# Forming the Strassen weight sums of the feed-forward pair units on the vector engine instead of GpSimd

A Trainium2 kernel in raw Bass, reviewed for correctness before it was run.

## The reference

~~~python
import math
import jax, jax.numpy as jnp
from jax import lax
import numpy as np
D_MODEL = 1024
BATCH = 1
SEQ = 1024
DEPTH = 2
N_A = DEPTH // 2
N_B = DEPTH - N_A
HEAD_DIM = 64
N_MAIN_HEADS = 12
D_MAIN = N_MAIN_HEADS * HEAD_DIM
N_MEM_HEADS = 4
D_MEMH = N_MEM_HEADS * HEAD_DIM
D_MIX = D_MAIN + D_MEMH
MEM_LEN = 256
D_DECAY_LORA = 64
D_AAA_LORA = 64
D_GATE_LORA = 160
D_SHIFT = 3 * D_MAIN + D_DECAY_LORA + D_AAA_LORA + D_GATE_LORA
D_IN_A = D_SHIFT + D_MEMH
D_IN_B = 2 * D_MAIN + D_MEMH
D_KV = 2 * D_MAIN + N_MAIN_HEADS
D_FF = 256 * (-(-8 * D_MODEL // (3 * 256)))
BLOCK_Q = 128
RMS_EPS = 1e-6
GN_EPS = 64e-5
ATTN_SCALE = HEAD_DIM ** -0.5
NEG_INF = -1e30
kernel_name = "rwkv7_fox_yoco_memory_hybrid"
def rms_norm(x, g, eps=RMS_EPS):
    xf = x.astype(jnp.float32)
    y = xf * lax.rsqrt(jnp.mean(xf * xf, axis=-1, keepdims=True) + eps)
    return (y * g.astype(jnp.float32)).astype(x.dtype)
def token_shift(u):
    return jnp.pad(u[:, :-1], ((0, 0), (1, 0), (0, 0)))
def split_heads(u, n):
    return u.reshape(u.shape[:-1] + (n, HEAD_DIM))
def swiglu(h, w_gate_up, w_down):
    gu = h @ w_gate_up
    return (jax.nn.silu(gu[..., :D_FF]) * gu[..., D_FF:]) @ w_down
def memory_attention(q_cols, mem, mem_norm_g, w_mem_kv, q_gain, k_gain):
    bsz, t = q_cols.shape[:2]
    q = rms_norm(split_heads(q_cols, N_MEM_HEADS), q_gain)
    kv = rms_norm(mem, mem_norm_g) @ w_mem_kv
    k = rms_norm(split_heads(kv[..., :D_MEMH], N_MEM_HEADS), k_gain)
    v = split_heads(kv[..., D_MEMH:], N_MEM_HEADS)
    s = jnp.einsum('bthd,bmhd->bhtm', q, k).astype(jnp.float32) * ATTN_SCALE
    p = jax.nn.softmax(s, axis=-1).astype(v.dtype)
    o = jnp.einsum('bhtm,bmhd->bthd', p, v)
    return o.reshape(bsz, t, D_MEMH)
def rwkv7_time_mix(u, mu, w0, w_up, a0, a_up, g_up, k_k, k_a, r_k, lnx_g, lnx_b):
    bsz, t = u.shape[:2]
    f32 = jnp.float32
    us = u + (token_shift(u) - u) * mu
    o = 0
    r = us[..., o:o + D_MAIN]; o += D_MAIN
    k = us[..., o:o + D_MAIN]; o += D_MAIN
    v = us[..., o:o + D_MAIN]; o += D_MAIN
    wd = us[..., o:o + D_DECAY_LORA]; o += D_DECAY_LORA
    ad = us[..., o:o + D_AAA_LORA]; o += D_AAA_LORA
    gd = us[..., o:o + D_GATE_LORA]
    w_log = -jax.nn.softplus(-(w0 + jnp.tanh(wd) @ w_up)) - 0.5
    decay = jnp.exp(-jnp.exp(w_log.astype(f32)))
    a = jax.nn.sigmoid(a0 + ad @ a_up)
    g = jax.nn.sigmoid(gd) @ g_up
    kk = split_heads((k * k_k).astype(f32), N_MAIN_HEADS)
    kk = kk * lax.rsqrt(jnp.maximum(jnp.sum(kk * kk, -1, keepdims=True), 1e-24))
    k = k * (1 + (a - 1) * k_a)
    rh, wh, kh, vh, ah = (split_heads(z.astype(f32), N_MAIN_HEADS) for z in (r, decay, k, v, a))
    def step(state, inp):
        r_t, w_t, k_t, v_t, kk_t, a_t = inp
        sa = jnp.einsum('bhvk,bhk->bhv', state, -kk_t)
        state = (state * w_t[:, :, None, :]
                 + sa[..., None] * (kk_t * a_t)[:, :, None, :]
                 + v_t[..., None] * k_t[:, :, None, :])
        return state, jnp.einsum('bhvk,bhk->bhv', state, r_t)
    xs = tuple(jnp.moveaxis(z, 1, 0) for z in (rh, wh, kh, vh, kk, ah))
    s0 = jnp.zeros((bsz, N_MAIN_HEADS, HEAD_DIM, HEAD_DIM), f32)
    _, y = lax.scan(step, s0, xs)
    y = jnp.moveaxis(y, 0, 1)
    mean = jnp.mean(y, -1, keepdims=True)
    var = jnp.mean(jnp.square(y - mean), -1, keepdims=True)
    yn = ((y - mean) * lax.rsqrt(var + GN_EPS)).reshape(bsz, t, D_MAIN)
    yn = yn * lnx_g.astype(f32) + lnx_b.astype(f32)
    bonus = jnp.sum(rh * kh * r_k.astype(f32), -1, keepdims=True) * vh
    out = (yn + bonus.reshape(bsz, t, D_MAIN)) * g.astype(f32)
    return out.astype(u.dtype)
def shared_kv(h, kv_norm_g, w_kv, b_f, k_gain):
    kvf = rms_norm(h, kv_norm_g) @ w_kv
    k = rms_norm(split_heads(kvf[..., :D_MAIN], N_MAIN_HEADS), k_gain)
    v = split_heads(kvf[..., D_MAIN:2 * D_MAIN], N_MAIN_HEADS)
    log_f = jax.nn.log_sigmoid((kvf[..., 2 * D_MAIN:] + b_f).astype(jnp.float32))
    c = jnp.cumsum(log_f, axis=1)
    return k, v, c
def forgetting_attention(q, k, v, c):
    t = q.shape[1]
    c_h = jnp.transpose(c, (0, 2, 1))
    outs = []
    for blk in range(t // BLOCK_Q):
        q0 = blk * BLOCK_Q
        q1 = q0 + BLOCK_Q
        s = jnp.einsum('bqhd,bkhd->bhqk', q[:, q0:q1], k[:, :q1]).astype(jnp.float32) * ATTN_SCALE
        s = s + c_h[:, :, q0:q1, None] - c_h[:, :, None, :q1]
        causal = jnp.arange(q1)[None, :] <= (q0 + jnp.arange(BLOCK_Q))[:, None]
        s = jnp.where(causal, s, NEG_INF)
        p = jax.nn.softmax(s, axis=-1).astype(v.dtype)
        outs.append(jnp.einsum('bhqk,bkhd->bqhd', p, v[:, :q1]))
    return jnp.concatenate(outs, axis=1)
def setup_inputs(seed: int = 0) -> dict:
    key = jax.random.key(seed)
    ks = iter(jax.random.split(key, 40))
    f32 = jnp.float32
    def nrm(shape, scale):
        return jax.random.normal(next(ks), shape, f32) * scale
    def gain(shape):
        return 1.0 + nrm(shape, 0.02)
    d = D_MODEL
    return {
        "x": nrm((BATCH, SEQ, d), 1.0),
        "mem": nrm((BATCH, MEM_LEN, d), 1.0),
        "mix_norm": gain((DEPTH, d)),
        "w_out": nrm((DEPTH, D_MIX, d), 0.5 * D_MIX ** -0.5),
        "mem_norm": gain((DEPTH, d)),
        "w_mem_kv": nrm((DEPTH, d, 2 * D_MEMH), d ** -0.5),
        "mem_q_gain": gain((DEPTH, HEAD_DIM)),
        "mem_k_gain": gain((DEPTH, HEAD_DIM)),
        "ffn_norm": gain((DEPTH, d)),
        "w_gate_up": nrm((DEPTH, d, 2 * D_FF), d ** -0.5),
        "w_down": nrm((DEPTH, D_FF, d), 0.5 * D_FF ** -0.5),
        "a_w_in": nrm((N_A, d, D_IN_A), d ** -0.5),
        "a_mu": jax.random.uniform(next(ks), (N_A, D_SHIFT), f32),
        "a_w0": nrm((N_A, D_MAIN), 0.5),
        "a_w_up": nrm((N_A, D_DECAY_LORA, D_MAIN), 0.1),
        "a_a0": nrm((N_A, D_MAIN), 0.5),
        "a_a_up": nrm((N_A, D_AAA_LORA, D_MAIN), 0.5 * D_AAA_LORA ** -0.5),
        "a_g_up": nrm((N_A, D_GATE_LORA, D_MAIN), D_GATE_LORA ** -0.5),
        "a_k_k": 0.85 + nrm((N_A, D_MAIN), 0.05),
        "a_k_a": 1.0 + nrm((N_A, D_MAIN), 0.05),
        "a_r_k": nrm((N_A, N_MAIN_HEADS, HEAD_DIM), 0.1),
        "a_lnx_g": gain((N_A, D_MAIN)),
        "a_lnx_b": nrm((N_A, D_MAIN), 0.02),
        "kv_norm": gain((d,)),
        "w_kv": nrm((d, D_KV), d ** -0.5),
        "b_f": 2.0 + nrm((N_MAIN_HEADS,), 0.5),
        "k_gain": gain((HEAD_DIM,)),
        "b_w_in": nrm((N_B, d, D_IN_B), d ** -0.5),
        "b_q_gain": gain((N_B, HEAD_DIM)),
    }
def reference(x, mem, mix_norm, w_out, mem_norm, w_mem_kv, mem_q_gain, mem_k_gain,
              ffn_norm, w_gate_up, w_down, a_w_in, a_mu, a_w0, a_w_up, a_a0, a_a_up,
              a_g_up, a_k_k, a_k_a, a_r_k, a_lnx_g, a_lnx_b, kv_norm, w_kv, b_f, k_gain,
              b_w_in, b_q_gain):
    bsz, t = x.shape[:2]
    def merge_and_ffn(x, l, main_out, mem_cols):
        mem_out = memory_attention(mem_cols, mem, mem_norm[l], w_mem_kv[l], mem_q_gain[l], mem_k_gain[l])
        x = x + jnp.concatenate([main_out, mem_out], axis=-1) @ w_out[l]
        return x + swiglu(rms_norm(x, ffn_norm[l]), w_gate_up[l], w_down[l])
    for i in range(N_A):
        l = i
        u = rms_norm(x, mix_norm[l]) @ a_w_in[i]
        main = rwkv7_time_mix(u[..., :D_SHIFT], a_mu[i], a_w0[i], a_w_up[i], a_a0[i], a_a_up[i],
                              a_g_up[i], a_k_k[i], a_k_a[i], a_r_k[i], a_lnx_g[i], a_lnx_b[i])
        x = merge_and_ffn(x, l, main, u[..., D_SHIFT:])
    k_sh, v_sh, c_sh = shared_kv(x, kv_norm, w_kv, b_f, k_gain)
    for j in range(N_B):
        l = N_A + j
        u = rms_norm(x, mix_norm[l]) @ b_w_in[j]
        q = rms_norm(split_heads(u[..., :D_MAIN], N_MAIN_HEADS), b_q_gain[j])
        o = forgetting_attention(q, k_sh, v_sh, c_sh).reshape(bsz, t, D_MAIN)
        main = o * jax.nn.sigmoid(u[..., D_MAIN:2 * D_MAIN])
        x = merge_and_ffn(x, l, main, u[..., 2 * D_MAIN:])
    return x
_drawn_inputs = setup_inputs
def setup_inputs(seed=0):
    import zlib
    import numpy as np
    out = dict(_drawn_inputs(seed))
    spreads = {}
    factors = {'mix_norm': 5.516,
     'mem_norm': 27.988,
     'mem_q_gain': 27.265,
     'mem_k_gain': 28.731,
     'ffn_norm': 20.93,
     'a_k_k': 64.0,
     'a_k_a': 3.89,
     'a_lnx_g': 64.0,
     'a_lnx_b': 64.0,
     'kv_norm': 50.464,
     'k_gain': 155.452,
     'b_q_gain': 51.049,
     'a_w0': 2.811,
     'a_w_up': 3.545,
     'b_f': 9.479}
    for name, (base, spread) in spreads.items():
        noise = np.random.default_rng([zlib.crc32(name.encode()), seed]).standard_normal(out[name].shape)
        drawn = base * np.exp(spread * noise) if base else spread * noise
        out[name] = __import__('jax').numpy.asarray(drawn.astype(out[name].dtype))
    for name, factor in factors.items():
        out[name] = (out[name] * factor).astype(out[name].dtype)
    return out
~~~

## The kernel before

This version passed the check below.

Parts that the change does not touch are left out, as marked.

~~~python
from contextlib import ExitStack
from collections import namedtuple
import math
import numpy as np
import concourse.bass as bass
from concourse import mybir
ALU = mybir.AluOpType
ACT = mybir.ActivationFunctionType
F32 = mybir.dt.float32
F32R = mybir.dt.float32r
AX_X = mybir.AxisListType.X
P = 128
D = 1024
KT = D // P
T = 1024
TT = T // P
HALF = 512
M = 256
HD = 64
D_MAIN = 768
PAIRS = D_MAIN // P
MEM_PAIRS = 2
D_FF = 2816
FT = D_FF // P
FF_GROUPS = [6, 6, 5, 5]
D_SHIFT = 2592
C = 64
RMS_EPS = 1e-6
GN_EPS = 64e-5
DECAY = math.exp(-0.5)
SCALE = HD ** -0.5
RAW = 4
RING = 7
HK = KT // 2
B_PLAN = [("gate" if PAIRS <= c < 2 * PAIRS else "head", c) for c in [6, 7, 0, 1, 2, 3, 4, 5, 12, 13, 8, 9, 10, 11]]
KV_PLAN = [("vt", 6), ("vt", 7)] + [("keys", c) for c in range(PAIRS)] + [("vt", c) for c in range(8, 12)] + [("f", 12)]
LEVELS = 5
FF_ORDER = [4, 5, 6, 7, 0, 1, 2, 3]
Unit = namedtuple("Unit", "kind strips sizes first pair")
def shape_constants():
    i = np.arange(P)
# ... lines 42 to 68 left out
class Program:
# ... lines 70 to 74 left out
    def sem(self, name):
        s = self.nc.alloc_semaphore(f"{self.phase}_{name}")
# ... lines 77 to 90 left out
    def phase_over(self):
        numbers = sorted(s.num for s in self.taken)
        first = 0
        for i in range(1, len(numbers) + 1):
            if i == len(numbers) or numbers[i] != numbers[i - 1] + 1:
                self.nc.gpsimd.sem_clear(range(numbers[first], numbers[i - 1] + 1))
                first = i
        for s in self.cleared:
            self.nc.release_semaphore(s)
# ... lines 100 to 107 left out
    def sb(self, ctx, name, shape, dt=F32):
        return ctx.enter_context(self.nc.sbuf_tensor(name, shape, dt))
    def strip(self, w, row0, tiles, col0, cols=P):
        return (w[row0:row0 + tiles * P, col0:col0 + cols].rearrange("(k p) c -> p k c", p=P), tiles, cols)
    def list_units(self):
        i = self.ins
        self.strips, self.units, self.block_at = [], [], []
        self.first = {}
        self.pairs = 0
        def mark(name):
            self.first[name] = len(self.units)
        def unit(kind, *sources):
            first = len(self.block_at)
            tiles = sources[0][1]
            sizes = [HK] * 7 if kind == "pair" else [(tiles + 1) // 2, tiles // 2]
            at = len(self.strips)
            for source in sources:
                self.strips.append((*source, first + len(sizes)))
            self.block_at += [(len(self.units), b) for b in range(len(sizes))]
            self.units.append(Unit(kind, list(range(at, len(self.strips))), sizes, first, self.pairs))
            self.pairs += kind == "pair"
        mark("in_a")
        self.a_plan = []
# ... lines 131 to 142 left out
        for l in range(2):
# ... lines 144 to 155 left out
            for f in range(FT):
# ... lines 157 to 160 left out
                else:
                    unit("pair", gate, up)
            mark(f"down{l}")
            f0 = 0
            for n in FF_GROUPS:
                for c in FF_ORDER:
                    unit("plain", self.strip(i["w_down"][l], f0 * P, n, c * P))
                f0 += n
        mark("end")
        self.plain_upto = [0]
        for u, _ in self.block_at:
            self.plain_upto.append(self.plain_upto[-1] + (self.units[u].kind == "plain"))
        self.raw_upto = 0
        self.block_upto = 0
    def first_block(self, u):
        return self.units[u].first if u < len(self.units) else len(self.block_at)
    def done(self, u):
        return self.first_block(u + 1)
    def loads_after(self, block):
        return [s for s in range(self.raw_upto, len(self.strips)) if s < RAW or self.strips[s - RAW][3] <= block]
    def load_strip(self, sp, s):
        src, tiles, cols, _ = self.strips[s]
        if s >= RAW:
            sp.wait_ge(self.w_lo, self.strips[s - RAW][3])
        sp.dma_start(self.raw[:, s % RAW, 0:tiles, 0:cols], src).then_inc(self.w_raw[s % RAW], 16)
    def raw_wait(self, engine, s):
        engine.wait_ge(self.w_raw[s % RAW], 16 * (s // RAW + 1))
    def block_source(self, j):
        u, b = self.block_at[j]
        unit = self.units[u]
        first = self.raw[:, unit.strips[0] % RAW]
        if unit.kind == "plain":
            k = b * unit.sizes[0]
            return first[:, k:k + unit.sizes[b], :]
        second = self.raw[:, unit.strips[1] % RAW]
        return (first[:, 0:HK, :], first[:, HK:KT, :], self.s2[:], second[:, 0:HK, :],
                first[:, 0:HK, :], first[:, HK:KT, :], second[:, HK:KT, :])[b]
    def split_block(self, pool, j):
        nc = self.nc
        u, b = self.block_at[j]
        unit = self.units[u]
        n, r = unit.sizes[b], j % RING
        source = self.block_source(j)
        if unit.kind == "plain":
            if b == 0:
                self.raw_wait(pool, unit.strips[0])
            if j >= RING:
                pool.wait_ge(self.block_done, j - RING + 1)
            nc.gpsimd.tensor_copy(self.whi[:, r, 0:n, :], source).then_inc(self.w_hi, 1)
            pool.wait_ge(self.w_hi, self.plain_upto[j + 1])
        else:
            a11, a12, s2, s1, s3, s4, a22 = (self.block_source(unit.first + i) for i in range(7))
            formed = 4 * unit.pair
            if b == 0:
                for s in unit.strips:
                    self.raw_wait(pool, s)
                pool.wait_ge(self.w_lo, j)
                nc.gpsimd.tensor_tensor(s1, s1, a22, ALU.add).then_inc(self.w_sum, 1)
                pool.wait_ge(self.w_sum, formed + 1)
                nc.gpsimd.tensor_tensor(s2, s1, a11, ALU.subtract).then_inc(self.w_sum, 1)
            if b == 2:
                pool.wait_ge(self.w_sum, formed + 2)
                pool.wait_ge(self.w_lo, j)
                nc.gpsimd.tensor_tensor(s3, s2, a22, ALU.subtract).then_inc(self.w_sum, 1)
                nc.gpsimd.tensor_tensor(s4, s4, s2, ALU.subtract).then_inc(self.w_sum, 1)
            pool.wait_ge(self.w_cast, j + 1 - self.plain_upto[j])
        nc.gpsimd.tensor_tensor(self.wlo[:, r, 0:n, :], source, self.whi[:, r, 0:n, :].bitcast(F32), ALU.subtract).then_inc(self.w_lo, 1)
    def cast_block(self, act, j):
        u, b = self.block_at[j]
        unit = self.units[u]
        if b in (0, 1, 6):
            self.raw_wait(act, unit.strips[b // 6])
        else:
            act.wait_ge(self.w_sum, 4 * unit.pair + (None, None, 2, 1, 3, 4)[b])
        if j >= RING:
            act.wait_ge(self.block_done, j - RING + 1)
        self.nc.scalar.activation(self.whi[:, j % RING, :, :], self.block_source(j), ACT.Copy).then_inc(self.w_cast, 1)
    def plain_gemm(self, pe, u, banks, operand, kind="fm", width=T, before_k=None):
        nc = self.nc
        unit = self.units[u]
        bank = self.ps
        mm = None
        tiles = sum(unit.sizes)
        n = min(width, HALF)
        parts = width // n
        if kind == "fm":
            k = 0
            for b, size in enumerate(unit.sizes):
                j = unit.first + b
                pe.wait_ge(self.w_lo, j + 1)
                for i in range(size):
                    if before_k is not None:
                        before_k(k)
                    for a, w in enumerate((self.whi, self.wlo)):
                        for lo in range(2 - a):
                            for part in range(parts):
                                mm = nc.tensor.matmul(bank[:, banks + part, 0:n], w[:, j % RING, i, :], operand(lo, k, part),
                                                      start=(k == 0 and a == 0 and lo == 0), stop=(k == tiles - 1 and a == 1))
                    k += 1
                mm.then_inc(self.block_done, 1)
        else:
            pe.wait_ge(self.w_lo, unit.first + 2)
            for t in range(width // P):
                o = bank[:, banks + t // 4, (t % 4) * P:(t % 4 + 1) * P]
                for k in range(tiles):
                    r, i = (unit.first + k // HK) % RING, k % HK
                    for lo in range(2):
                        for w in (self.whi, self.wlo)[:2 - lo]:
                            mm = nc.tensor.matmul(o, operand(lo, k, 0)[:, t * P:(t + 1) * P], w[:, r, i, :],
                                                  start=(k == 0 and lo == 0 and w is self.whi), stop=(k == tiles - 1 and lo == 1))
            mm.then_inc(self.block_done, 2)
    def halves(self, hi, lo, width=T):
        n = min(width, HALF)
        return lambda which, k, part: (hi, lo)[which][:, k, part * n:(part + 1) * n]
    def product(self, pe, j, bank, block, start, stop):
        pe.wait_ge(self.w_lo, j + 1)
        r = j % RING
        for k in range(HK):
# ... lines 279 to 284 left out
    def build(self):
        nc, ctx = self.nc, self.ctx
        with ctx:
# ... lines 288 to 292 left out
            self.ps = ctx.enter_context(nc.psum_tensor("ps", [P, 8, HALF], F32))
            dram = lambda name, shape: nc.dram_tensor(name, shape, F32, kind="Internal").ap()
# ... lines 295 to 301 left out
            self.w_raw = [ctx.enter_context(nc.semaphore(f"w_raw{r}")) for r in range(RAW)]
            self.w_sum = ctx.enter_context(nc.semaphore("w_sum"))
            self.w_cast = ctx.enter_context(nc.semaphore("w_cast"))
            self.w_hi = ctx.enter_context(nc.semaphore("w_hi"))
            self.w_lo = ctx.enter_context(nc.semaphore("w_lo"))
            self.block_done = ctx.enter_context(nc.semaphore("block_done"))
            self.params_in = ctx.enter_context(nc.semaphore("params_in"))
            self.out_stored = ctx.enter_context(nc.semaphore("out_stored"))
# ... lines 310 to 328 left out
    def alloc_ring(self, ctx, tag):
        self.raw = self.sb(ctx, f"w_raw_{tag}", [P, RAW, KT, P])
        self.s2 = self.sb(ctx, f"w_sum_{tag}", [P, HK, P])
        self.whi = self.sb(ctx, f"w_hi_{tag}", [P, RING, HK, P], F32R)
        self.wlo = self.sb(ctx, f"w_lo_{tag}", [P, RING, HK, P], F32R)
# ... lines 334 to 341 left out
    def phase_load(self):
        nc, ins, ps = self.nc, self.ins, self.ps
        with ExitStack() as scope:
# ... lines 345 to 412 left out
            def _(dve):
# ... lines 414 to 421 left out
                a, b = self.place_params["a_k_a"], self.place_params["one_minus_k_a"]
                nc.vector.tensor_scalar(self.params[:, b:b + PAIRS], self.params[:, a:a + PAIRS], -1.0, 1.0, ALU.mult, ALU.add)
                for name in ("mem_q_gain0", "mem_q_gain1", "b_q_gain"):
                    nc.vector.tensor_scalar(self.param(name), self.param(name), -SCALE, None, ALU.mult)
                o, m = self.place_params["one_minus_mu"], self.place_params["mu"]
                nc.vector.tensor_scalar(self.params[:, o:o + 20], self.params[:, m:m + 20], -1.0, 1.0, ALU.mult, ALU.add)
                nc.vector.tensor_scalar(self.params[:, o + 20:o + 21], self.params[:, mu_last:mu_last + 1],
                                                        -1.0, 1.0, ALU.mult, ALU.add).then_inc(stage_zero, 1)
            @block.tensor
            def _(pe):
# ... lines 432 to 443 left out
                nc.tensor.transpose(ps[:, 4, 0:rows], stage[0:rows, :], self.const("ident")[0:rows, 0:rows]).then_inc(params_turned, 1)
            @block.gpsimd
            def _(pool):
                pool.wait_ge(stage_zero, 1)
                for row, n, cols, src in loads[0::2]:
                    pool.dma_start(stage[row:row + n, cols], src).then_inc(self.params_in, 16)
                for j in range(2):
                    self.split_block(pool, j)
# ... lines 452 to 465 left out
    def norm_dve(self, dve, gain, sq, rms):
        nc, ps = self.nc, self.ps
        for k in range(KT):
            dve.wait_ge(self.h_hi, k + 1)
            nc.vector.scalar_tensor_tensor(out=self.hl[:, k, :], in0=self.X[:, k, :], scalar=self.param(gain, k),
                                           in1=self.hh[:, k, :].bitcast(F32), op0=ALU.mult, op1=ALU.subtract).then_inc(self.h_lo, 1)
        for k in range(1, KT):
            dve.wait_ge(self.squared, k + 1)
            if k > 1:
                dve.wait_ge(self.added, k - 1)
            nc.vector.tensor_tensor(rms[:], sq[:, 0, :] if k == 1 else rms[:], sq[:, k % 2, :], ALU.add).then_inc(self.added, 1)
        dve.wait_ge(self.root, 1)
        nc.vector.reciprocal(rms[:], sq[:, 0, :]).then_inc(self.rms_out, 1)
# ... lines 479 to 505 left out
    def norm_and_gemm(self, block, name, plan, work, gain):
# ... lines 507 to 539 left out
        if has_mem:
            mem_of = [[i for i, (kind, c) in enumerate(plan) if kind in ("memk", "memv") and c[0] == l] for l in range(2)]
            mem_prep = {3: 0, mem_of[0][-1] + 1: 1}
            MEM_SUM, MEM_SPREAD = 4, 7
# ... lines 544 to 556 left out
        def _(sp):
# ... lines 558 to 560 left out
            for i in range(n + 2):
# ... lines 562 to 570 left out
                elif kinds[i] == "shift":
                    sp.wait_ge(formed, before(i, "shift") + 1)
                elif i in heads:
                    sp.wait_ge(head_out, heads.index(i) + 1)
# ... lines 575 to 582 left out
        @block.gpsimd
        def _(pool):
            for j in range(split_from, split_to):
                if has_mem and j == self.first_block(s0 + MEM_SUM + 5):
                    pool.wait_ge(mem_ms, 1)
                    nc.gpsimd.tensor_tensor(self.mem_small[:, 2, :], self.mem_small[:, 1, :], self.const("minus_half")[:, 0:2], ALU.pow).then_inc(mem_rn, 1)
                self.split_block(pool, j)
        @block.scalar
# ... lines 591 to 639 left out
        def _(dve):
# ... lines 641 to 644 left out
            for i, (kind, c) in enumerate(plan):
# ... lines 646 to 652 left out
                if i == MEM_SUM + 1 and has_mem:
                    dve.wait_ge(mem_sums, 1)
                    link(nc.vector.tensor_reduce(self.mem_small[:, 0, :], ps[:, 6, 0:2 * KT].rearrange("p (k t) -> p t k", k=KT), AX_X, ALU.add))
                    nc.vector.tensor_scalar(self.mem_small[:, 1, :], self.mem_small[:, 0, :], 1.0 / D, RMS_EPS, ALU.mult, ALU.add).then_inc(mem_ms, 1)
                if i == MEM_SPREAD + 1 and has_mem:
                    dve.wait_ge(mem_bc, 1)
# ... lines 659 to 664 left out
                if kind == "shift":
# ... lines 666 to 670 left out
                    nc.vector.scalar_tensor_tensor(
                        out=out[:, 1:T], in0=scaled[:, j % 2, 0:T - 1], scalar=mu, in1=out[:, 1:T], op0=ALU.mult, op1=ALU.add).then_inc(formed, 1)
                elif kind == "memk":
                    nc.vector.tensor_tensor(out[:, 0:M], ps[:, 2 * (i % 3), 0:M], self.mem_rms[:], ALU.mult).then_inc(self.psum_free, 1)
# ... lines 675 to 684 left out
                elif kind == "f":
                    nc.vector.tensor_tensor(sq[0:12, 1, :], u[0:12, :], rms[0:12, :], ALU.mult).then_inc(gate_in, 1)
                    dve.wait_ge(gate_in, 1)
                    nc.vector.tensor_scalar(sq[0:12, 1, :], sq[0:12, 1, :], self.param("b_f")[0:12, :], None, ALU.add).then_inc(gate_in, 1)
                    dve.wait_ge(gate_in, 2)
                    dve.wait_ge(soft, 3)
                    link(nc.vector.scalar_tensor_tensor(out=sq[0:12, 1, :], in0=sq[0:12, 1, :], scalar=0.0,
                                                        in1=sq[0:12, 0, :], op0=ALU.min, op1=ALU.subtract))
                    nc.vector.tensor_tensor_scan(out[0:12, :], self.ones_row, sq[0:12, 1, :], 0.0,
                                                 ALU.mult, ALU.add).then_inc(self.psum_free, 1)
                else:
                    nc.vector.tensor_tensor(out, u, rms[:], ALU.mult).then_inc(self.psum_free, 1)
# ... lines 697 to 768 left out
    def phase_rwkv(self):
        nc, ins, ps = self.nc, self.ins, self.ps
        STEPS = T // 256
        S = PAIRS * STEPS
        NC = T // C
        with ExitStack() as ctx:
# ... lines 775 to 794 left out
            MV, TA, TB, MRB, TK, TV, MRK = range(7)
# ... lines 796 to 1205 left out
            @block.gpsimd
            def _(pool):
                def rsqrt(ready, buffer, done, p):
                    pool.wait_ge(ready, p + 1)
                    nc.gpsimd.tensor_tensor(buffer[:, 1, :], buffer[:, 0, :], self.const("minus_half"), ALU.pow).then_inc(done, 1)
                mask = lambda name, n: self.const(name).rearrange("p (a c) -> p a c", a=1).broadcast_to([P, n, C])
                def joins(n):
                    pool.wait_ge(piece_dve, 6 * n + 3)
                    for l in range(1, LEVELS + 1):
                        if n:
                            pool.wait_ge(u_done, LEVELS * (n - 1) + l)
                        nc.gpsimd.tensor_tensor(join[:, l - 1], lab[:], mask(f"join{l}", 4), ALU.mult).then_inc(join_done, 1)
                        if l == 1:
                            eight = xx[:, n % 2].rearrange("p m u c -> p (m u) c")
                            nc.gpsimd.tensor_tensor(eight, eight, mask("ident64", 8), ALU.add).then_inc(x0, 1)
                rsqrt(kk_ms, small, kk_rn, 0)
                joins(0)
# ... lines 1223 to 1232 left out
            def _(dve):
                link = self.linker(dve, self.vector_link)
                tt, stt, ts = nc.vector.tensor_tensor, nc.vector.scalar_tensor_tensor, nc.vector.tensor_scalar
                def prepare(p, stage, j=0):
                    b = p % 2
                    rp, kp, kkp, ap = r[:, b, :], k[:, b, :], kk[:, b, :], a[:, b, :]
                    if stage == "scan":
                        dve.wait_ge(z_act, 2 * p + 2)
                        dve.wait_ge(rk_sum, 2 * p)
                        nc.vector.tensor_tensor_scan(tmp[:], runs[:], cum[:], 0.0, ALU.mult, ALU.add).then_inc(cum_done, 1)
                    elif stage == "kk_ms":
                        dve.wait_ge(kk_sum, p + 1)
# ... lines 1245 to 1274 left out
                def group_norm(p, stage, j=0):
                    yp = y[:, p % 2, :]
                    if stage == "ms":
                        dve.wait_ge(gn_sum, p + 1)
                        ts(small_gn[:, 0, :], sums, 1.0 / HD, GN_EPS, ALU.mult, ALU.add).then_inc(gn_ms, 1)
                    elif stage == "scale":
                        dve.wait_ge(gn_bc, 2 * p + j + 1)
# ... lines 1282 to 1341 left out
                def tail(o, i):
# ... lines 1343 to 1349 left out
                    elif i == "rbar":
                        dve.wait_ge(gh_done, o + 1)
                        dve.wait_ge(y_done, o)
                        now = r[:, p % 2, q * 2 * P:(q + 1) * 2 * P].rearrange("p (t b c) -> p b t c", t=2, b=2)
                        tt(rbar[:].rearrange("p (t b c) -> p b t c", t=2, b=2), pair_banks(4, 0, 1), now, ALU.add).then_inc(rbar_done, 1)
                        nc.vector.tensor_copy(y[:, p % 2, q * 2 * P:(q + 1) * 2 * P].rearrange("p (t b c) -> p b t c", t=2, b=2),
                                              pair_banks(4, 4 * C, 1)).then_inc(y_local, 1)
                    elif i == "y":
                        dve.wait_ge(y_done, o + 1)
                        dve.wait_ge(y_local, o + 1)
                        now = y[:, p % 2, q * 2 * P:(q + 1) * 2 * P]
                        tt(now, now, ps[:, 5, 0:4 * C], ALU.add).then_inc(y_added, 1)
                    else:
                        c = 4 * q + i
# ... lines 1364 to 1366 left out
                        stt(out=state[:, p % 2, c + 1, :], in0=ps[:, 4, cols64(0, i % 2)], scalar=chunk_decay[:, p % 2, c:c + 1],
                            in1=hmat[:, i, :], op0=ALU.mult, op1=ALU.add).then_inc(st_new, 1)
                nc.vector.memset(dec[:, :, 0:1], 1.0)
                link(nc.vector.memset(runs[:], 1.0))
# ... lines 1371 to 1386 left out
                for s in range(S + 1):
# ... lines 1388 to 1391 left out
                    for l in range(1, LEVELS + 1):
# ... lines 1393 to 1397 left out
                        if s < S:
# ... lines 1399 to 1402 left out
                            if l < LEVELS:
                                now = xx[:, s % 2].rearrange("p m u c -> p m (u c)")
                                tt(now, now, ps[:, 0:2, 0:4 * C], ALU.add).then_inc(xx_added, 1)
                            else:
                                now = xx[:, s % 2, 1].rearrange("p u c -> p (u c)")
                                tt(now, now, ps[:, 1, 0:4 * C], ALU.add).then_inc(xx_added, 1)
                        if s and l == 2:
                            tail(o, "rbar")
# ... lines 1411 to 1430 left out
    def phase_fox(self):
        nc, ps = self.nc, self.ps
        with ExitStack() as ctx:
# ... lines 1434 to 1449 left out
            N = len(units)
# ... lines 1451 to 1466 left out
            @block.gpsimd
            def _(pool):
                future = self.const("future").rearrange("p (a c) -> p a c", a=1).broadcast_to([P, TT, P])
                for p in range(PAIRS):
                    pool.wait_ge(rest_in, 48 * (p + 1))
                    if p >= 2:
                        pool.wait_ge(lowest, 2 * TT * (p - 1))
                    for h in range(2):
                        nc.gpsimd.tensor_tensor(decay_masked[:, p % 2, h, :].rearrange("p (t c) -> p t c", t=TT),
                                                decay[:, p % 2, h, :].rearrange("p (t c) -> p t c", t=TT), future, ALU.add).then_inc(masked, 1)
            @block.tensor
            def _(pe):
# ... lines 1479 to 1568 left out
            def _(dve):
                link = self.linker(dve, self.vector_link)
                flat = lambda x: x.rearrange("p a c -> p (a c)")
                for i in range(N + 3):
                    n = i - 2
                    if 0 <= n < N and n % 4 == 3:
                        p, t = units[n]
                        dve.wait_ge(spread, n // 4 + 1)
                        for m in range(4):
                            last = nc.vector.tensor_tensor(scale[:, n // 4 % 2, m * P:(m + 1) * P], ps[:, 7, m * P:(m + 1) * P],
                                                           gate[:, p % 2, units[n - 3 + m][1] * P:(units[n - 3 + m][1] + 1) * P], ALU.mult)
                        last.then_inc(scaled, 1)
                    n = i
                    if n < N:
# ... lines 1583 to 1615 left out
                    if 0 <= n < N and n % 4 == 3:
# ... lines 1617 to 1619 left out
                        for m in range(4):
                            last = nc.vector.tensor_tensor(self.X[:, p, units[n - 3 + m][1] * P:(units[n - 3 + m][1] + 1) * P], ps[:, 6, m * P:(m + 1) * P],
                                                           scale[:, n // 4 % 2, m * P:(m + 1) * P], ALU.mult)
                        last.then_inc(stored, 1)
        self.phase_over()
    def phase_mem_attention(self, layer, q_at):
        nc, ps = self.nc, self.ps
        name = f"mem{layer}"
        with ExitStack() as ctx:
# ... lines 1629 to 1631 left out
            MT = M // P
# ... lines 1633 to 1645 left out
            N = len(units)
# ... lines 1647 to 1658 left out
            @block.gpsimd
            def _(pool):
                for j in refill:
                    self.split_block(pool, j)
# ... lines 1663 to 1706 left out
            def _(act):
                for i in range(N + 2):
                    n = i
                    if n < N:
# ... lines 1711 to 1715 left out
                        for h in range(2):
                            u = 2 * (n % 4) + h
                            last = nc.scalar.activation(prob[:, n % 2, h, :], ps[:, n % 2 * 2 + h, 0:M], ACT.Exp, bias=least[:, n % 2, h:h + 1], scale=-1.0,
                                                        accum_out=total[:, n // 4 % 2, u:u + 1])
                        last.then_inc(exped, 1)
                    n = i - 1
                    if 0 <= n < N and n % 2 == 1:
# ... lines 1723 to 1757 left out
    def phase_out_and_ffn(self, l):
        nc, ps = self.nc, self.ps
        with ExitStack() as scope:
# ... lines 1761 to 1765 left out
            with ExitStack() as ctx:
# ... lines 1767 to 1783 left out
                @block.gpsimd
                def _(pool):
                    for j in range(split_from, split_to):
                        self.split_block(pool, j)
# ... lines 1788 to 1799 left out
                def _(dve):
                    for k in range(KT):
                        dve.wait_ge(self.h_hi, k + 1)
                        nc.vector.tensor_tensor(self.hl[:, k, :], self.X[:, k, :], self.hh[:, k, :].bitcast(F32), ALU.subtract).then_inc(self.h_lo, 1)
                    dve.wait_ge(self.loaded, 16)
                    for i in range(KT):
                        dve.wait_ge(self.block_done, self.done(s0 + i))
                        nc.vector.tensor_tensor(self.X[:, i, :], self.X[:, i, :], self.bank2(i % 3), ALU.add).then_inc(self.psum_free, 1)
                        if i >= 1:
                            dve.wait_ge(self.squared, i + 1)
                            if i > 1:
                                dve.wait_ge(self.added, i - 1)
                            nc.vector.tensor_tensor(acc, sq[:, 0, :] if i == 1 else acc, sq[:, i % 2, :], ALU.add).then_inc(self.added, 1)
                @block.tensor
                def _(pe):
# ... lines 1815 to 1822 left out
    def phase_ffn(self, l, acc):
        nc, ps, X, st = self.nc, self.ps, self.X, self.st
        u0, d0, end = self.first[f"up{l}"], self.first[f"down{l}"], self.first["kv" if l == 0 else "end"]
        last_pair = self.first_block(d0 - 1)
        groups, f0 = [], 0
# ... lines 1828 to 1830 left out
        G = len(groups)
# ... lines 1832 to 1836 left out
        with ExitStack() as ctx:
# ... lines 1838 to 1856 left out
            two = lambda x: x.rearrange("p (a c) -> p a c", a=2)
            first = lambda f: self.first_block(u0 + f + 1)
            snaps = lambda f: 2 + 4 * (f - 1)
            tile_hi = lambda t: bh[:].rearrange("p b k c -> p (b k c)")[:, place(t) * T:(place(t) + 1) * T]
# ... lines 1861 to 1865 left out
            def _(sp):
                at = [0]
                def load_upto(u):
                    while at[0] < len(loads) and loads[at[0]] <= self.units[min(u, len(self.units) - 1)].strips[-1]:
                        self.load_strip(sp, loads[at[0]])
                        at[0] += 1
# ... lines 1872 to 1879 left out
                for f in range(1, FT):
                    load_upto(min(u0 + f + 3, d0 - 1) if f < FT - 2 else d0 + 2 * (f - FT + 3) - 1)
                    store(f - 1)
                    if f == 4:
# ... lines 1884 to 1902 left out
                load_upto(len(self.units))
            @block.gpsimd
            def _(pool):
                for j in range(split_from, split_to):
                    self.split_block(pool, j)
            @block.scalar
            def _(act):
                copy = lambda out, x: nc.scalar.activation(out, x, ACT.Copy)
                def cast_sum(n):
                    act.wait_ge(t_formed, (2, 1, 3, 4)[n])
                    if n == 3:
                        act.wait_ge(self.block_done, self.done(u0 + 1))
                    copy(bh[:, sums_of[n][0], :, :], sums_of[n][1]).then_inc(t_hi, 1)
                def silu(f):
# ... lines 1917 to 1929 left out
                for i in range(3):
                    self.cast_block(act, first(1) + i)
                act.wait_ge(self.block_done, self.done(u0))
                act.wait_ge(t_formed, 2)
                copy(gate(0), ps[:, 0:2, :]).then_inc(snapped, 1)
                for i in range(3, 5):
                    self.cast_block(act, first(1) + i)
                for n in range(3):
                    cast_sum(n)
                act.wait_ge(self.block_done, self.done(u0 + 1))
                act.wait_ge(t_lo, 2)
                copy(up(0), ps[:, 3:5, :]).then_inc(snapped, 1)
# ... lines 1942 to 1964 left out
                        act.wait_ge(act_stored[f % 2], 16 * (f // 2))
                    copy(up(f)[:, 1, :], ps[:, b + 1, :]).then_inc(snapped, 1)
                    ahead(3, 4, 5) if f + 1 < FT else ahead(4, 5)
                    silu(f)
                    act.wait_ge(self.block_done, j + 7)
                    copy(up(f)[:, 0, :], ps[:, b, :]).then_inc(snapped, 1)
                    ahead(6)
                for g in range(1, G):
                    for i in range(groups[g][1]):
                        cast_tile(groups[g][0] + i)
            @block.vector
            def _(dve):
                tt = nc.vector.tensor_tensor
                def sum_rest(n):
                    dve.wait_ge(t_hi, n + 1)
                    b, x = sums_of[n]
                    tt(bl[:, b, :, :], x, bh[:, b, :, :].bitcast(F32), ALU.subtract).then_inc(t_lo, 1)
                def scale_gate(f):
                    if f == 0:
                        dve.wait_ge(rms_spread, 1)
                        dve.wait_ge(snapped, 1)
                    else:
                        dve.wait_ge(summed, 3 * f)
                    tt(gate(f), gate(f), rms, ALU.mult).then_inc(scaled, 1)
                def scale_up(f):
                    dve.wait_ge(snapped, snaps(f + 1))
                    tt(up(f), up(f), rms, ALU.mult).then_inc(up_scaled, 1)
                    dve.wait_ge(up_scaled, f + 1)
                    dve.wait_ge(silu_done, f + 1)
                    tt(up(f), up(f), gate(f), ALU.mult).then_inc(act_full, 1)
                def tile_rest(t):
                    dve.wait_ge(act_hi, t + 1)
                    tt(tile_lo(t), staged(t), tile_hi(t).bitcast(F32), ALU.subtract).then_inc(act_lo, 1)
                for k in range(KT):
                    dve.wait_ge(self.h_hi, k + 1)
                    tt(blocks_of(bl, k), two(X[:, k, :]), blocks_of(bh, k).bitcast(F32), ALU.subtract).then_inc(self.h_lo, 1)
                dve.wait_ge(self.root, 1)
                nc.vector.reciprocal(tokens[:, 1, :], tokens[:, 0, :]).then_inc(self.rms_out, 1)
                dve.wait_ge(self.h_lo, KT)
                tt(T1, T1, T3, ALU.subtract).then_inc(t_formed, 1)
                dve.wait_ge(t_formed, 1)
                tt(T2, X[:, HK:KT, H2], T1, ALU.subtract).then_inc(t_formed, 1)
                dve.wait_ge(t_formed, 2)
                tt(T3, T3, T2, ALU.subtract).then_inc(t_formed, 1)
                tt(T4, T4, T2, ALU.subtract).then_inc(t_formed, 1)
                for n in range(3):
                    sum_rest(n)
                scale_gate(0)
                sum_rest(3)
                scale_up(0)
                for f in range(1, FT):
                    j, b = first(f), base(f + 1)
                    last = f == FT - 1
                    dve.wait_ge(self.block_done, j + 2)
                    dve.wait_ge(snapped, snaps(f) + 1)
                    tt(gate(f)[:, 0, :], gate(f)[:, 0, :], ps[:, b + 2, :], ALU.add).then_inc(summed, 1)
                    for t in range(4 if last else 0):
                        tile_rest(t)
                    dve.wait_ge(self.block_done, j + 5)
                    dve.wait_ge(snapped, snaps(f) + 3)
                    tt(up(f)[:, 1, :], up(f)[:, 1, :], ps[:, b, :], ALU.add).then_inc(summed, 1)
                    for t in range(4, groups[0][1] if last else 4):
                        tile_rest(t)
                    dve.wait_ge(self.block_done, j + 6)
                    tt(gate(f)[:, 1, :], gate(f)[:, 1, :], ps[:, b + 1, :], ALU.add).then_inc(summed, 1)
                    scale_gate(f)
                    scale_up(f)
                dve.wait_ge(x_first, 16)
                for g in range(G):
                    for i, c in enumerate(FF_ORDER):
                        if g + 1 < G and i < groups[g + 1][1]:
                            tile_rest(groups[g + 1][0] + i)
                        n = KT * g + i
                        if n == 0:
                            dve.wait_ge(x_gate, 16)
                        if n == HK:
                            dve.wait_ge(x_up, 16)
                        if g:
                            dve.wait_ge(self.psum_free, n)
                        dve.wait_ge(self.block_done, self.done(d0 + n))
                        at = base(FT + 1 + n)
                        tt(two(X[:, c, :]), two(X[:, c, :]), ps[:, at:at + 2, :], ALU.add).then_inc(self.psum_free, 1)
            @block.tensor
            def _(pe):
                mmul = nc.tensor.matmul
                for t in range(TT):
                    mm = mmul(ps[:, 6, t:t + 1], acc[:, t * P:(t + 1) * P], self.const("ones"), start=True, stop=True)
                mm.then_inc(self.sums, 1)
                def operand(lo, k, part):
                    b = (0, 6)[part] if k < HK else (1, 5)[part]
                    return (bh, bl)[lo][:, b, k % HK, :]
                def spread_tokens(k):
                    if k == HK:
                        pe.wait_ge(self.rms_out, 1)
                        for t in range(TT):
                            mm = mmul(ps[:, 6 + t // 4, (t % 4) * P:(t % 4 + 1) * P], tokens[:, 1, t:t + 1].broadcast_to([P, P]),
                                      self.const("ident"), start=True, stop=True)
                        mm.then_inc(rms_spread, 1)
                self.plain_gemm(pe, u0, base(0), operand, before_k=lambda k: pe.wait_ge(self.h_lo, k + 1))
                self.plain_gemm(pe, u0 + 1, base(1), operand, before_k=spread_tokens)
                for f in range(1, FT):
                    j, b = first(f), base(f + 1)
                    if f < 3:
                        pe.wait_ge(snapped, f)
                    else:
                        pe.wait_ge(snapped, snaps(f - 1))
                        pe.wait_ge(summed, 3 * (f - 2))
# ... lines 2072 to 2133 left out
_INS = ["x", "mem", "mix_norm", "w_out", "mem_norm", "w_mem_kv", "mem_q_gain", "mem_k_gain", "ffn_norm", "w_gate_up", "w_down",
        "a_w_in", "a_mu", "a_w0", "a_w_up", "a_a0", "a_a_up", "a_g_up", "a_k_k", "a_k_a", "a_r_k", "a_lnx_g", "a_lnx_b",
        "kv_norm", "w_kv", "b_f", "k_gain", "b_w_in", "b_q_gain"]
def kernel(**inputs):
# ... lines 2138 to 2142 left out
    for name, a in [(n, inputs[n]) for n in _INS] + [("consts", consts)]:
        a = np.ascontiguousarray(a)
        arrays[f"in_{name}"] = a
        aps[name] = nc.dram_tensor(f"in_{name}", a.shape, F32, kind="ExternalInput").ap()
    out = nc.dram_tensor("out_x", (1, T, D), F32, kind="ExternalOutput").ap()
# ... lines 2148 to 2153 left out
~~~

## The change

Each gate/up pair unit needs four sums of its weight quarters (s1 to s4) before they are cast and split into high and low parts. GpSimd formed these sums in between its own splits. The change moves them into two helpers, `early_sums` (s1, s2) and `late_sums` (s3, s4), which the vector engine runs one pair ahead inside the feed-forward loop. GpSimd is left with only the low-part subtraction, so the weight pipeline should be less bound by it.

~~~diff
--- before.py
+++ after.py
@@ -208,24 +208,26 @@
                 pool.wait_ge(self.block_done, j - RING + 1)
             nc.gpsimd.tensor_copy(self.whi[:, r, 0:n, :], source).then_inc(self.w_hi, 1)
             pool.wait_ge(self.w_hi, self.plain_upto[j + 1])
         else:
-            a11, a12, s2, s1, s3, s4, a22 = (self.block_source(unit.first + i) for i in range(7))
-            formed = 4 * unit.pair
-            if b == 0:
-                for s in unit.strips:
-                    self.raw_wait(pool, s)
-                pool.wait_ge(self.w_lo, j)
-                nc.gpsimd.tensor_tensor(s1, s1, a22, ALU.add).then_inc(self.w_sum, 1)
-                pool.wait_ge(self.w_sum, formed + 1)
-                nc.gpsimd.tensor_tensor(s2, s1, a11, ALU.subtract).then_inc(self.w_sum, 1)
-            if b == 2:
-                pool.wait_ge(self.w_sum, formed + 2)
-                pool.wait_ge(self.w_lo, j)
-                nc.gpsimd.tensor_tensor(s3, s2, a22, ALU.subtract).then_inc(self.w_sum, 1)
-                nc.gpsimd.tensor_tensor(s4, s4, s2, ALU.subtract).then_inc(self.w_sum, 1)
             pool.wait_ge(self.w_cast, j + 1 - self.plain_upto[j])
         nc.gpsimd.tensor_tensor(self.wlo[:, r, 0:n, :], source, self.whi[:, r, 0:n, :].bitcast(F32), ALU.subtract).then_inc(self.w_lo, 1)
+    def early_sums(self, dve, u):
+        unit = self.units[u]
+        a11, _, s2, s1, _, _, a22 = (self.block_source(unit.first + i) for i in range(7))
+        for s in unit.strips:
+            self.raw_wait(dve, s)
+        dve.wait_ge(self.w_lo, unit.first)
+        self.nc.vector.tensor_tensor(s1, s1, a22, ALU.add).then_inc(self.w_sum, 1)
+        dve.wait_ge(self.w_sum, 4 * unit.pair + 1)
+        self.nc.vector.tensor_tensor(s2, s1, a11, ALU.subtract).then_inc(self.w_sum, 1)
+    def late_sums(self, dve, u):
+        unit = self.units[u]
+        _, _, s2, _, s3, s4, a22 = (self.block_source(unit.first + i) for i in range(7))
+        dve.wait_ge(self.w_sum, 4 * unit.pair + 2)
+        dve.wait_ge(self.w_lo, unit.first + 2)
+        self.nc.vector.tensor_tensor(s3, s2, a22, ALU.subtract).then_inc(self.w_sum, 1)
+        self.nc.vector.tensor_tensor(s4, s4, s2, ALU.subtract).then_inc(self.w_sum, 1)
     def cast_block(self, act, j):
         u, b = self.block_at[j]
         unit = self.units[u]
         if b in (0, 1, 6):
@@ -2006,24 +2008,30 @@
                 tt(T2, X[:, HK:KT, H2], T1, ALU.subtract).then_inc(t_formed, 1)
                 dve.wait_ge(t_formed, 2)
                 tt(T3, T3, T2, ALU.subtract).then_inc(t_formed, 1)
                 tt(T4, T4, T2, ALU.subtract).then_inc(t_formed, 1)
+                self.early_sums(dve, u0 + 2)
+                self.late_sums(dve, u0 + 2)
                 for n in range(3):
                     sum_rest(n)
                 scale_gate(0)
                 sum_rest(3)
                 scale_up(0)
                 for f in range(1, FT):
                     j, b = first(f), base(f + 1)
                     last = f == FT - 1
+                    if not last:
+                        self.early_sums(dve, u0 + f + 2)
                     dve.wait_ge(self.block_done, j + 2)
                     dve.wait_ge(snapped, snaps(f) + 1)
                     tt(gate(f)[:, 0, :], gate(f)[:, 0, :], ps[:, b + 2, :], ALU.add).then_inc(summed, 1)
                     for t in range(4 if last else 0):
                         tile_rest(t)
                     dve.wait_ge(self.block_done, j + 5)
                     dve.wait_ge(snapped, snaps(f) + 3)
                     tt(up(f)[:, 1, :], up(f)[:, 1, :], ps[:, b, :], ALU.add).then_inc(summed, 1)
+                    if not last:
+                        self.late_sums(dve, u0 + f + 2)
                     for t in range(4, groups[0][1] if last else 4):
                         tile_rest(t)
                     dve.wait_ge(self.block_done, j + 6)
                     tt(gate(f)[:, 1, :], gate(f)[:, 1, :], ps[:, b + 1, :], ALU.add).then_inc(summed, 1)
~~~

## The check

The check is the build for the chip, then a run in the instruction-level simulator with its race detector on. The run must end, and the outputs must be finite and agree with the reference within bounds. The ways it can end:

A. it passes
B. a data race: two accesses to the same memory (SBUF, PSUM or DRAM) that nothing orders, a PSUM bank conflict among them
C. a semaphore race: a wait that different increments can meet, or an increment or clear that is not ordered with a wait and can change what the wait sees
D. deadlock or hang: instructions wait on each other for ever, whether the build finds the cycle, the simulator stops, or the run times out
E. NaN or inf turns up in an output or on the way
F. wrong values: finite, but they differ from the reference by more than the check allows
G. a read of memory that was never written or still holds another tile's data, or an access out of bounds
H. the build refuses the kernel: no space, an operand or instruction that the hardware rules do not allow, or a check of the builder such as low-precision accumulation
I. the chip stops the program with an error

## The review, before the run

**Trip count.** The pairs are units u0+2 to u0+FT, since `first(f)` is `first_block(u0 + f + 1)`. The vector engine calls the helpers once for u0+2, then for u0+f+2 with f = 1 to FT-2. That makes 21 pairs, each served once and in order. Each adds 4 to `w_sum`, matching `4 * unit.pair` across both layers. Only the vector engine now increments `w_sum`, so its values arrive in program order.

**Operands.** The unpacking follows `block_source`: 0 a11, 1 a12, 2 s2, 3 s1, 4 s3 (over a11), 5 s4 (over a12), 6 a22. All are fp32 [128, 4, 128] in SBUF starting at partition 0. The arithmetic is the same as before.

**Raw strips.** The vector engine waits for both strips itself. GpSimd no longer does. `cast_block` waits on strip 0 for b = 0, 1 and strip 1 for b = 6, or on `w_sum` for b = 2 to 5, and GpSimd then waits on `w_cast`. Every GpSimd read is therefore ordered behind the DMA or the sum. A slot is reloaded only after `w_lo` reaches the unit's end, which implies that all casts, sums and splits are finished. The same chain keeps a later `w_raw` increment behind the new vector waits.

**Shared `self.s2`.** Pair f+1 overwrites it after `dve.wait_ge(self.w_lo, unit.first)`. By then pair f's s3/s4, cast and split have all ended, through `w_sum`, `w_cast` and `w_lo`.

**In-place s3 and s4.** s3 overwrites a11 and s4 overwrites a12. The wait on `unit.first + 2` covers the splits of blocks 0 and 1, and each split follows its cast. The s2 operation's read of a11 is covered by the wait on `4 * unit.pair + 2`. The s1-to-s2 read on the same engine also has its own wait.

**Deadlock is the main risk**, because these waits now sit in the vector queue.

- **Startup.** Let F be pair 1's first block. `early_sums` needs `w_lo` ≥ F. Block F-1 needs only `block_done` ≥ F-7, which is output-projection work of the previous phase. `late_sums` needs F and F+1 cast, hence `block_done` ≥ F-5, also from that phase. ScalarE casts F and F+1 before it stops at F+2 for s2. The shown ScalarE order puts those casts before `copy(gate(0), ...)`, and `root` must precede them because t_formed 2 depends on it. In the earlier version the cast of F+2 already needed both strips, and later vector work needed ScalarE's subsequent `cast_sum`. The loads of these two strips can therefore not depend on that later work.

- **Steady state, early.** At trip f, `early_sums` for pair f+1 needs pair f fully split. Its block 6 is cast by `ahead(6)` at the end of ScalarE's trip f-1 and needs pair f-1 finished on TensorE. The preceding `scale_up(f-1)` already waited for all four snapshots of f-1. Sync issues pair f+1's strips by trip f-1, or for pair 2 no later than the start of trip 1, before `store(0)`.

- **Steady state, late.** `late_sums` follows the wait for `snaps(f) + 3`. `ahead(3, 4, 5)` comes after that snapshot and casts go in block order, so blocks 0 to 2 are already cast. These need `block_done` of at most j+3. ScalarE then waits for s3/s4, and the vector engine issues them before waiting for j+6. TensorE can finish pair f because all of its low parts exist. `silu(f)` comes later in both orders.

- **Tail.** `if not last` prevents any access to a down unit. Pair FT-1 is loaded at sync trip FT-3 and summed at vector trip FT-2.

**Ring slots.** `cast_block` still waits on `block_done` before overwriting `whi`, and `w_cast` carries that to the `wlo` write. Plain blocks are unchanged.

**PSUM and memory.** No PSUM access or buffer allocation changes. Every sum reads loaded or already formed data.

The least trusted place is `late_sums` between the second `summed` operation and `tile_rest`, because ScalarE and the vector engine wait on each other there. The order worked out above has no cycle. Parts of ScalarE's trip and sync's `f == 4` section are not shown, which leaves some residual doubt.

A 87%, B 3%, C 2%, D 5%, E 0.5%, F 1%, G 0.5%, H 0.7%, I 0.3%.

Forecast: A.

## The result

The version passed the check. It also gave the right result on a Trainium2 chip.

## An earlier try

An earlier version of this change deadlocked:

~~~text
DeadlockException: Deadlock detected!
simulate(): machine quiescent with 20 timeline(s) still parked — deadlock:
  core 0 I-13343: parked on SemWait { wait: SyncWait { sync_type: semaphore, id: 107, ant_name: Some("w_lo"), wait_mode: sem_ge_imm, wait_value: Some(89), wait_reg: None }, receive_overhead_ns: 0 }
  core 0 I-13623: parked on SemWait { wait: SyncWait { sync_type: semaphore, id: 105, ant_name: Some("w_cast"), wait_mode: sem_ge_imm, wait_value: Some(5), wait_reg: None }, receive_overhead_ns: 35 }
  core 0 I-13625: parked on DeviceAcquire { device: Engine { engine: Pool, component: WAIT_STAGE }, role: OTHER, parts: DeviceParts { mask: 65535, mode: 0 } }
  core 0 I-13627: parked on DeviceAcquire { device: Engine { engine: Pool, component: WAIT_STAGE }, role: OTHER, parts: DeviceParts { mask: 65535, mode: 0 } }
  core 0 I-13629: parked on DeviceAcquire { device: Engine { engine: Pool, component: WAIT_STAGE }, role: OTHER, parts: DeviceParts { mask: 65535, mode: 0 } }
  core 0 I-13631: parked on DeviceAcquire { device: Engine { engine: Pool, component: WAIT_STAGE }, role: OTHER, parts: DeviceParts { mask: 65535, mode: 0 } }
[cut]
~~~

From that version to this one:

~~~diff
--- before.py
+++ after.py
@@ -2004,21 +2004,21 @@
                 nc.vector.reciprocal(tokens[:, 1, :], tokens[:, 0, :]).then_inc(self.rms_out, 1)
                 dve.wait_ge(self.h_lo, KT)
                 tt(T1, T1, T3, ALU.subtract).then_inc(t_formed, 1)
                 dve.wait_ge(t_formed, 1)
                 tt(T2, X[:, HK:KT, H2], T1, ALU.subtract).then_inc(t_formed, 1)
                 dve.wait_ge(t_formed, 2)
                 tt(T3, T3, T2, ALU.subtract).then_inc(t_formed, 1)
                 tt(T4, T4, T2, ALU.subtract).then_inc(t_formed, 1)
                 self.early_sums(dve, u0 + 2)
+                self.late_sums(dve, u0 + 2)
                 for n in range(3):
                     sum_rest(n)
-                self.late_sums(dve, u0 + 2)
                 scale_gate(0)
                 sum_rest(3)
                 scale_up(0)
                 for f in range(1, FT):
                     j, b = first(f), base(f + 1)
                     last = f == FT - 1
                     if not last:
                         self.early_sums(dve, u0 + f + 2)
                     dve.wait_ge(self.block_done, j + 2)
~~~

## Which parts matter

Each of these was run through the same check:

- the change without its part at lines 2010 to 2010 (from `for n in range(3):`) of the kernel before: deadlocked ("DeadlockException: Deadlock detected! / simulate(): machine quiescent with 20 timeline(s) still parked — deadlock: /   core 0 I-13343: parked on SemWait { wait: SyncWait { sync_type: semaphore, id: 107, ant_name: Some("w_lo"), wait_mode: sem_ge_imm, wait_value: Some(89), wait_reg: None }, receive_overhead_ns: 0 }")
- the change without its part at lines 2018 to 2018 (from `dve.wait_ge(self.block_done, j + 2)`) of the kernel before: deadlocked ("DeadlockException: Deadlock detected! / simulate(): machine quiescent with 18 timeline(s) still parked — deadlock: /   core 0 I-13349: parked on SemWait { wait: SyncWait { sync_type: semaphore, id: 107, ant_name: Some("w_lo"), wait_mode: sem_ge_imm, wait_value: Some(96), wait_reg: None }, receive_overhead_ns: 0 }")

## Why

**Startup order.** The earlier try decides this place. Its vector order was `early_sums(dve, u0 + 2)`, then the three `sum_rest(n)`, then `late_sums(dve, u0 + 2)`. ScalarE's order is the casts of blocks 0 to 2, `copy(gate(0), ps[:, 0:2, :])`, the casts of blocks 3 and 4, then `cast_sum(n)`.

The cast of block 4 waits for `4 * unit.pair + (None, None, 2, 1, 3, 4)[b]`, which is 3 for the first pair. Only `late_sums` raises `w_sum` to 3.

`sum_rest(0)` waits for `t_hi` 1, which `cast_sum(0)` raises. So the vector engine stood at `sum_rest(0)`, ahead of `late_sums`, and ScalarE stood at block 4, ahead of `cast_sum(0)`. Each held what the other needed.

The dump fits. One wait is on `w_cast` with `wait_value: Some(5)`. In the printed code only GpSimd waits on `w_cast`, with `j + 1 - self.plain_upto[j]`. That expression counts pair blocks only, so 5 is block 4 of the first pair. The list is cut, so the two halves of the cycle are read from the code.

This version calls `late_sums` before the loop of `sum_rest(n)`. Its wait on `w_sum` is met by `early_sums` just before it. Its wait `dve.wait_ge(self.w_lo, unit.first + 2)` adds, to what `early_sums` has already waited for, the casts and splits of blocks 0 and 1. ScalarE issues those casts before block 2, and none of them needs `t_hi` or `t_lo`.

**Every pair needs its sums.** Without the two startup calls, `w_sum` stays at 0 and the cast of block 2 never passes. That run deadlocked. Without `early_sums` in the loop, `w_sum` stops at 4. The next pair's block 2 and `late_sums` both wait for 6, and that run deadlocked too. The printed `w_lo` values, 89 and 96, lie one seven-block pair apart. This fits Sync waiting at `sp.wait_ge(self.w_lo, self.strips[s - RAW][3])`, though the dump does not name the engine.

**Loop order.** In each trip f before the last ScalarE makes its third snapshot, runs `ahead(3, 4, 5)`, then `silu(f)` and the fourth snapshot. The vector engine waits for `snaps(f) + 3`, adds, and calls `late_sums` before `scale_up(f)`. Had `late_sums` followed `scale_up(f)`, the wait for `snaps(f + 1)` would need the fourth snapshot, which stands behind the casts that need s3 and s4. That slip is not run.

**Buffers.** `self.s2` serves every pair. `dve.wait_ge(self.w_lo, unit.first)` holds the next write until the previous pair is fully split, and each split follows its cast. s3 and s4 overwrite a11 and a12. The wait for `unit.first + 2` covers the cast and the split of each, and `4 * unit.pair + 2` covers the read of a11 by the s2 operation.

s2 reads s1 on the same engine. The Trainium skill's page "VectorE: DVE Perf Modes" reports stale same-engine reads without a semaphore. `dve.wait_ge(self.w_sum, 4 * unit.pair + 1)` closes that.

GpSimd lost its strip waits for the pair units, but `w_cast` orders it behind ScalarE, which waits for the strips or the sums. `w_sum` still has one incrementing engine, now the vector engine, and rises by 4 per pair over 21 pairs in each of the two layers.

**Not settled.** No run removes a single wait or the loop's `late_sums`, so their necessity rests on the code. Whether the change is faster is not shown.

## On a chip

The version also gave the right result on a Trainium2 chip, so correctness there rests on a run. Speed is open: the Trainium skill's page "SBUF — State Buffer" says a vector instruction with two SBUF inputs contends with a GpSimd instruction that reads SBUF. The new sums and GpSimd's splits are such a pair, and no timing is shown.

## The review in hindsight

The forecast was right. What carried it was following the engines in queue order, above all in "Steady state, late", where it placed `late_sums` between the third snapshot and the wait for j+6, ahead of the cast of blocks 4 and 5.

There is one real gap, in the startup paragraph. It says that "later vector work needed ScalarE's subsequent `cast_sum`", but uses this only to argue about strip loads. It stops at the cast of F+2 and never reaches `for i in range(3, 5):`, whose block 4 needs `w_sum` 3 before any `cast_sum`. That is the constraint which makes `late_sums` before `sum_rest(n)` necessary, and the earlier try deadlocked on exactly this order. The three places, `range(3, 5)`, `cast_sum(n)` and `sum_rest(n)`, were all readable.

It named the loop's `late_sums` as the least trusted place, while the startup order was at least as fragile. Its conclusion that the startup holds was correct, but the argument did not cover the step that decided an actual run.

## What to carry to other kernels

When work moves from one engine's queue to another's, its old place in the first queue no longer orders it. Write out in code order the queue it joins and the queues of the engines that wait on it or that it waits on (here the cycle ran between the vector engine and ScalarE, not GpSimd's old queue), and check each wait that stands before the moved increment and what now stands behind the moved waits. Do this for the startup code as well as for the loop: here the same two calls deadlocked or passed depending on which side of three `sum_rest` calls one of them stood. Where a consumer takes several values from one counter, check each value it needs, not only the first.
